# A change to a kernel

A Trainium2 kernel in raw Bass. Each change is traced through the code before it is run; then its result is given, and at the end why.

## The inputs

From the reference program:

~~~python
D_MODEL = 1024
BATCH = 1
SEQ = 256
DEPTH = 1
DEC_BATCH = 8
DEC_SEQ = 1
PAST_LEN = 2048
PAGE_SIZE = 128
N_BRANCH = 4
BR_WIDTH = D_MODEL // 2
N_GROUPS = 4
GROUP_CH = BR_WIDTH // N_GROUPS
CHUNK = 128
CONV_B_WIDTH = 3
POOL_WINDOWS = (2, 4, 8, 16)
POOL_STATE = max(POOL_WINDOWS) - 1
CONF_WIDTH = 31
N_EXPERTS = 64
TOP_K = 8
N_EXPERT_GROUPS = 8
TOPK_GROUPS = 4
D_EXPERT = D_MODEL // 4
D_SHARED = D_EXPERT
ROUTED_SCALE = 2.5
EPS = 1e-6
A_COLS = 2 * BR_WIDTH
B_COLS = 3 * BR_WIDTH
C_COLS = BR_WIDTH
D_COLS = 2 * BR_WIDTH
G_COLS = N_BRANCH * D_MODEL
IN_COLS = A_COLS + B_COLS + C_COLS + D_COLS + G_COLS
IN_SPLITS = (A_COLS, A_COLS + B_COLS, A_COLS + B_COLS + C_COLS, A_COLS + B_COLS + C_COLS + D_COLS)
kernel_name = "hybrid_gated_conv_pool_chunkmlp_moe_decoder_step"
~~~

The reference program's inputs, by name, type and shape:

~~~text
x_prompt: float32 [1, 256, 1024]
x_sample: float32 [8, 1, 1024]
state_conv: float32 [1, 8, 2, 512]
state_pool: float32 [1, 8, 15, 512]
state_conf: float32 [1, 8, 30, 512]
c_prompt: float32 [1, 1024]
c_sample: float32 [8, 1024]
ada_w: float32 [1, 1024, 6144]
ada_b: float32 [1, 6144]
norm1_g: float32 [1, 1024]
norm2_g: float32 [1, 1024]
w_in: float32 [1, 1024, 8192]
sgu_ln_g: float32 [1, 512]
sgu_ln_b: float32 [1, 512]
sgu_w: float32 [1, 4, 128, 128]
sgu_b: float32 [1, 4, 128]
conv_w: float32 [1, 3, 512]
pool_w: float32 [1, 4, 128, 128]
pool_scale: float32 [1, 512]
conf_w: float32 [1, 31, 512]
conf_b: float32 [1, 512]
conf_ln_g: float32 [1, 512]
conf_ln_b: float32 [1, 512]
w_branch: float32 [1, 4, 512, 1024]
w_out: float32 [1, 1024, 1024]
router_w: float32 [1, 1024, 64]
router_bias: float32 [1, 64]
e_gate: float32 [1, 64, 1024, 256]
e_up: float32 [1, 64, 1024, 256]
e_down: float32 [1, 64, 256, 1024]
s_gate: float32 [1, 1024, 256]
s_up: float32 [1, 1024, 256]
s_down: float32 [1, 256, 1024]
final_g: float32 [1024]
~~~

## The kernel

This version passes the check below. Parts that the changes do not touch are left out, as marked.

~~~python
from contextlib import ExitStack
import numpy as np
import concourse.bass as bass
from concourse import mybir
F32 = mybir.dt.float32
F32R = mybir.dt.float32r
I32 = mybir.dt.int32
BF16 = mybir.dt.bfloat16
ALU = mybir.AluOpType
ACT = mybir.ActivationFunctionType
AX = mybir.AxisListType
P = 128
D = 1024
KT = D // P
BR = D // 2
CT = BR // P
SEQ = 256
NS = 8
TOK = SEQ + NS
TILES = [(0, P), (P, P), (2 * P, NS)]
NC_ROWS = NS + 1
HC, HP, HF = 2, 15, 30
NE = 64
NG = 8
TOPG = 4
FE = D // 4
EPS = 1e-6
ROUTED_SCALE = 2.5
BLK = 512
UNIT = BLK // 2
ADA_TILE = 32
ADA_COLS = BLK // 4
RING = 4
NBANK = 8
R_CONFW, R_CONVW, R_CONFB, R_CLNG, R_CLNB, R_PSC, R_N1G, R_ADAB = 0, 31, 34, 35, 36, 37, 38, 40
NPROW = 44
BR_ORDER = (2, 1, 0, 3)
BLOCKS = ([("win", j) for j in (1, 7, 6, 3, 4, 5, 2, 0)]
          + [x for k in BR_ORDER for x in (("win", 8 + 2 * k), ("win", 9 + 2 * k), ("br", k))]
          + [("out", 0), ("out", 1)])
SPLIT = [(kind, j, h) for kind, j in BLOCKS for h in range(2)]
SPLIT_AT = {u: i for i, u in enumerate(SPLIT)}
FIRST_UNIT = SPLIT[0]
K_HALVES = SPLIT[0:2]
FIRST_BRANCH = SPLIT_AT["win", 8 + 2 * BR_ORDER[0], 0]
PER_BRANCH = 6
AHEAD = 4
BEHIND = 3
MIX_JOBS = ((2, 0), (0, 0), (2, 1), (0, 1), (1, 0), (1, 1))
MIX_ORDER = (2, 0, 1)
FINAL_ORDER = (2, 0, 1)
# ... lines 52 to 66 stand in the diff
        elif kind == "win":
            k, half = (j - 8) // 2, (j - 8) % 2
            means = half == 0 and k == BR_ORDER[3]
            out += (["cmean"] if means else []) + [("zg", k, 4 * half + c) for c in range(2)]
            out += (["cvar"] if means else []) + [("zg", k, 4 * half + c) for c in range(2, CT)]
            if half == 0:
                out.append(("ada", 4 + 2 * BR_ORDER.index(k)))
        elif kind == "br":
            n = BR_ORDER.index(j)
            out += [("pr", j, d) for d in range(4)] + [("ada", 5 + 2 * n)] + [("pr", j, d) for d in range(4, KT)]
    for t, j in MIX_JOBS:
        out.append(("mix", t, j))
        if (t, j) == (0, 1):
            out += [("h2T", 2, h) for h in range(2)]
    out += [("h2T", 0, h) for h in range(2)] + ["logit_first"] + [("h2T", MIX_ORDER[-1], h) for h in range(2)]
    out += ["logit", ("shared_gate", 0), "slot", ("shared_up", 0), "order", ("shared_gate", 1), "sort_turn", "sort", ("shared_up", 1), "lists"]
    return out
JOBS = jobs_of_mixer()
JOB = {name: i for i, name in enumerate(JOBS)}
FIRST_BANK = (LIST_BANK - JOB["lists"]) % NBANK
SORT_BANK, LAST_SHARED_BANK = 2, 4
BANK_OF_LATE_JOB = {"sort_turn": SORT_BANK, "sort": SORT_BANK, ("shared_up", 1): LAST_SHARED_BANK}
def banks_of_mixer():
    used = [0] * NBANK
    out = {}
    for name in JOBS:
        b = BANK_OF_LATE_JOB.get(name, (JOB[name] + FIRST_BANK) % NBANK)
        out[name] = b, used[b]
        used[b] += 1
    return out, used
BANK_OF_JOB, USES_OF_BANK = banks_of_mixer()
assert BANK_OF_JOB["order"][0] == SORT_BANK
def bank_of(name):
    return BANK_OF_JOB[name]
def last_job(u, q):
    kind, j, h = u
    if kind == "br":
        return "pr", j, 4 * h + 2 * q + 1
    if kind == "out":
        return "mix", MIX_JOBS[-1][0], j
    if j < 8:
        return "z", j, 2 * h + q
    return "zg", (j - 8) // 2, 4 * (j % 2) + 2 * h + q
BIG = 4096.0
OUTSIDE = 4096.0
CAP = P
ROUNDS = -(-TOK // CAP)
UNROLL = 4
NPARAM = 8
HALF = CAP // 2
QUARTER = CAP // 4
FIXED = 2
GROUPS = NE // UNROLL - 1
LIGHT_GROUPS = 2
FULL_GROUPS = GROUPS - LIGHT_GROUPS
ROWS_OF_JOB = (CAP, QUARTER, HALF, QUARTER)
ROWS_OF_LIGHT_JOB = (QUARTER, HALF, QUARTER, HALF)
ROWS_OF_FIRST_JOB = (CAP, CAP, QUARTER, HALF)
LARGE = FIXED + FULL_GROUPS
OVER_QUARTER = LARGE + FULL_GROUPS + 2 * LIGHT_GROUPS + 1
SHARED_FROM = 3
RANK_SCALE = float(1 << 20)
LAST = NE // UNROLL - 1
SUMS_FROM = SHARED_FROM + 2
SUMMED = LAST - SUMS_FROM
SCATTERED = NE - UNROLL - SUMMED
SUM_STEPS = 12
LAST_ROWS_AT = (0, 0, HALF, QUARTER)
LAST_BANKS = ((5, 6), (0, 1))
SAMPLE_BANK = LIST_BANK
# ... lines 137 to 140 left out
def bass_decoder_step(nc, x_prompt, x_sample, state_conv, state_pool, state_conf, c_prompt, c_sample,
# ... lines 142 to 147 left out
    with ExitStack() as ctx:
# ... lines 149 to 176 left out
        gluP = take(CT * (HF + TOK)).rearrange("p (c t) -> p c t", c=CT)
        zcP = take(CT * (HP + TOK)).rearrange("p (c t) -> p c t", c=CT)
        AT_CGP = used[0]
        cgP = take(CT * (HC + TOK)).rearrange("p (c t) -> p c t", c=CT)
        convH = take(CT * NS * HC).rearrange("p (c s h) -> p c s h", c=CT, h=HC)
        poolH = take(CT * NS * HP).rearrange("p (c s h) -> p c s h", c=CT, h=HP)
        confH = take(CT * NS * HF).rearrange("p (c s h) -> p c s h", c=CT, h=HF)
# ... lines 184 to 192 left out
        AT_LN, AT_SGU = AT_V + 3 * BR, AT_V + 5 * BR
# ... lines 194 to 196 left out
        sgub, poolw, wsT = [mid[:, AT_SGU + n * BR:AT_SGU + (n + 1) * BR].rearrange("p (g q) -> p g q", g=CT) for n in range(3)]
# ... lines 198 to 204 left out
        w00 = sb("w00", [NS, CT])
# ... lines 206 to 233 left out
        wdiag = keys[0:NS, 0, 0:CT * NS].rearrange("p (c s) -> p c s", c=CT)
# ... lines 235 to 253 left out
        hist = mT[:, :, :].rearrange("p k t -> p (k t)")[:, 0:4 * BR].rearrange("p (n c) -> p n c", n=4)
# ... lines 255 to 257 left out
        wsr = bc[:, 0, 0:BR].rearrange("p (g q) -> p g q", g=CT)
# ... lines 259 to 279 left out
        prod = xnf[:, 544:784].rearrange("p (s h) -> p s h", s=NS)
# ... lines 281 to 307 left out
        names = """cnt_ready ld_c ya_ready v_stored row_out rows_spread sh_load ld_mod2 consts tables_zero x2_sq
                   sh_down_load h2_stored up_done down_done shared_done x_xt x_w tokens_in to_token_ready bank3_copied bank4_gated y_high_ready sum_full sum_chain token_step last_sum x_fin x_gated x_added
                   fin_ready out_done pool_chain ld_stage wg_masked states_done w_hi w_lo h2_ready
# ... lines 311 to 318 left out
        S = {n: sem(n) for n in names}
# ... lines 320 to 325 left out
        def await_full(eng, name):
            b, before = bank_of(name)
            eng.wait_ge(bank_full[b], before + 1)
            return psum[:, b, :]
        def free(ins, name):
            return ins.then_inc(bank_free[bank_of(name)[0]], 1)
# ... lines 332 to 419 left out
        def _(sp):
            sp.dma_start(crow[0:NS], c_sample).then_inc(S["ld_c"], 16)
            sp.dma_start(crow[NS:NC_ROWS], c_prompt).then_inc(S["ld_c"], 16)
            def load(dst, src, name):
                sp.dma_start(dst, src).then_inc(S[name], 16)
# ... lines 425 to 427 left out
            def load_parameters():
                load(wsr, sgu_w[0].rearrange("g p q -> p g q"), "ld_stage")
                load(hist[0:NS * HC, 0, :], state_conv[0].rearrange("s h c -> (s h) c"), "ld_stage")
                load(hist[0:NS * HP, 1, :], state_pool[0].rearrange("s h c -> (s h) c"), "ld_stage")
                for a in range(2):
                    load(hist[0:4 * HF, 2 + a, :], state_conf[0, 4 * a:4 * a + 4].rearrange("s h c -> (s h) c"), "ld_stage")
# ... lines 434 to 436 left out
                with nc.allow_non_contiguous_dma(reason="one weight per group"):
                    load(w00[:], sgu_w[0, :, 0, 0:1].rearrange("g a -> a g").to_broadcast([NS, CT]), "ld_param")
# ... lines 439 to 449 left out
            for i, u in enumerate(SPLIT):
# ... lines 451 to 473 left out
            for a, w in enumerate((s_gate, s_up)):
                sp.dma_start(sh_gu[:, :, a, :], w[0].rearrange("(p k) f -> p k f", k=KT)).then_inc(S["sh_load"], 16)
            sp.wait_ge(S["consts"], 2)
            for table in (y_even, y_odd):
                for t0, p, a in ((0, P, 2), (SEQ, NS, 1)):
# ... lines 479 to 530 left out
            def load_added():
                sp.wait_ge(S["x_sc"], 16 * NE * (ROUNDS - 1))
                for t, (t0, n) in enumerate(TILES):
# ... lines 534 to 536 left out
            for m, t in enumerate(FINAL_ORDER):
                t0, n = TILES[t]
                sp.wait_ge(S["fin_ready"], m + 1)
                dst = y_sample[:, 0, :] if t == 2 else y_prompt[0, t0:t0 + n, :]
                sp.dma_start(dst, x_sb[0:n, t, :]).then_inc(S["out_done"], 16)
            sp.wait_ge(S["out_done"], 3 * 16)
        @block.gpsimd
        def _(pool):
# ... lines 545 to 585 left out
            g.memset(gluP[:, :, 0:HF], 0.0)
            g.memset(zcP[:, :, 0:HP], 0.0)
            g.memset(cgP[:, :, 0:HC], 0.0)
# ... lines 589 to 592 left out
            pool.wait_ge(S["ld_stage"], 5 * 16)
            g.affine_select(out=wsr, in_=wsr, compare_op=ALU.is_ge, fill=0.0, base=0,
                            pattern=[[0, CT], [-1, P]], channel_multiplier=1).then_inc(S["wg_masked"], 1)
            with nc.allow_non_contiguous_dma(reason="history rows"):
                g.dma_start(conv_s[0, :, 0:HC - 1, :], state_conv[0, :, 1:HC, :]).then_inc(S["states_done"], 16)
                g.dma_start(pool_s[0, :, 0:HP - 1, :], state_pool[0, :, 1:HP, :]).then_inc(S["states_done"], 16)
                g.dma_start(conf_s[0, :, 0:HF - 1, :], state_conf[0, :, 1:HF, :]).then_inc(S["states_done"], 16)
            def spread(i):
                await_freed(pool, ("ada", 5 + 2 * i))
                if i == 0:
                    await_freed(pool, "wsT")
# ... lines 604 to 607 left out
                g.dma_start(h_table[i:i + 1], mod[NS:NC_ROWS, i * D:(i + 1) * D]).then_inc(S["row_out"], 16)
# ... lines 609 to 614 left out
            for m, t in enumerate(MIX_ORDER):
# ... lines 616 to 685 left out
        def _(pe):
            mm = nc.tensor.matmul
            def claim(name):
                b, before = bank_of(name)
                need(pe, bank_free[b], before)
                return psum[:, b, :]
            def full(ins, name):
                ins.then_inc(bank_full[bank_of(name)[0]], 1)
# ... lines 694 to 704 left out
            def turn(out, src, rows):
                return nc.tensor.transpose(out, src, ident[0:rows, 0:rows])
            pe.wait_ge(S["consts"], 1)
            pe.wait_ge(S["c_silu"], 1)
            out = claim("cT")
            for k in range(KT):
                last = turn(out[:, k * NC_ROWS:(k + 1) * NC_ROWS], crow[:, k * P:(k + 1) * P], NC_ROWS)
            full(last, "cT")
            await_freed(pe, "cT")
            def ada_first(half, pairs):
                if pairs[0] == 0:
                    claim(("ada_first", half))
                out = psum[:, bank_of(("ada_first", half))[0], :]
                for k in range(2 * pairs[0], 2 * pairs[-1] + 2):
# ... lines 719 to 725 left out
                    else:
                        full(last, ("ada_first", half))
            def first_mod_turned(half):
                out = claim(("modT", half))
                for a in range(2):
                    pe.wait_ge(S["first_mod_ready"], 2 * half + a + 1)
                    last = turn(out[:, a * P:(a + 1) * P], first_mod[:, 2 * a + half, :], P)
                full(last, ("modT", half))
            def ada(j):
                pe.wait_ge(ada_full[j % 4], 16 * (j // 4 + 2))
                w = ada_view(j)
                out = claim(("ada", j))
                for k in range(KT):
                    for q in range(4):
                        last = mm(out[q * ADA_TILE:q * ADA_TILE + NC_ROWS, 0:ADA_COLS], cT[:, k, 0:NC_ROWS], w[:, k, q * ADA_COLS:(q + 1) * ADA_COLS],
                                  start=(k == 0), stop=(k == KT - 1), tile_position=(0, q * ADA_TILE))
                full(last, ("ada", j))
            def rows_turned(m):
                out = claim(("hT", m))
                for a in range(2):
                    k = 2 * m + a
                    for t in range(2):
                        last = turn(out[:, a * SEQ + t * P:a * SEQ + (t + 1) * P], xn[:, t, k * P:(k + 1) * P], P)
                full(last, ("hT", m))
            ada_first(0, range(2))
            pe.wait_ge(S["x_norm"], 3)
            for m in range(3):
                rows_turned(m)
            ada_first(0, range(2, 3))
            rows_turned(3)
            out = claim("hT_samples")
            for k in range(KT):
                last = turn(out[:, k * NS:(k + 1) * NS], xn[0:NS, 2, k * P:(k + 1) * P], NS)
            full(last, "hT_samples")
            pe.wait_ge(S["ld_prow"], 9 * 16)
            out = claim("prow0")
            for c in range(CT):
                last = turn(out[:, c * NPROW:(c + 1) * NPROW], prow[:, c * P:(c + 1) * P], NPROW)
            full(last, "prow0")
            ada_first(0, range(3, 4))
            first_mod_turned(0)
            def first_columns(half, cs, ks):
                j = FIRST_UNIT[1]
                w = {c: [x[:, :, (c % 2) * P:(c % 2 + 1) * P] for x in parts("win", j, half, c // 2)] for c in cs}
                if half == 0 and ks[0] == 0:
                    for c in cs:
                        claim(("z", j, c))
                for k in ks:
                    pe.wait_ge(S["h_split"], CT * half + k + 1)
                    for c in cs:
                        last = mm3(psum[:, bank_of(("z", j, c))[0], 0:TOK], [x[:, k, :] for x in w[c]],
                                   [as_r(hT_hi[:, CT * half + k, :]), as_r(hT[:, CT * half + k, :])],
                                   start=(half == k == 0), stop=(half == 1 and k == CT - 1))
                        if half == 1 and k == CT - 1:
                            full(last, ("z", j, c))
                return last
            first_columns(0, (0, 1), range(CT)).then_inc(S["first_half_used"], 1)
            ada_first(1, range(3))
            first_columns(0, (2,), range(CT))
            ada_first(1, range(3, 4))
            first_columns(0, (3,), range(2))
            first_mod_turned(1)
            first_columns(0, (3,), range(2, CT)).then_inc(S["first_half_used"], 1)
            first_columns(1, (0, 1), range(CT))
            first_columns(1, (2, 3), range(CT))
            STATE_AFTER = {("z", 3, 1): ("st_conf", ("z", 6, CT - 1), gluP, SEQ, HF + NS),
                           ("z", 5, 1): ("st_conv", ("z", 4, CT - 1), cgP, SEQ, HC + NS),
                           ("z", 2, 1): ("st_pool", ("z", 5, CT - 1), zcP, SEQ, HP + NS)}
            def columns(j, names, first=0):
                for c, name in enumerate(names, first):
                    if name in STATE_AFTER:
                        state(*STATE_AFTER[name])
                    w = parts("win", j, c // 2, c % 2)
                    out = claim(name)
                    for k in range(KT):
                        last = mm3(out[:, 0:TOK], [x[:, k, :] for x in w], [as_r(hT_hi[:, k, :]), as_r(hT[:, k, :])],
                                   start=(k == 0), stop=(k == KT - 1))
                    full(last, name)
            def state(name, made_of, src, at, n):
                await_freed(pe, made_of)
                out = claim(name)
# ... lines 807 to 826 stand in the diff
                        for c in range(CT):
                            last = turn(out[0:n, c * P:(c + 1) * P], v_cols[:, c, t0:t0 + n], P)
                        full(last, ("vt", t))
            pe.wait_ge(S["v_ready"], 1)
            pe.wait_ge(S["ws_ready"], 1)
            for c in range(CT):
                out = claim(("sg", c))
                for t in range(2):
                    mm(out[:, t * P:(t + 1) * P], v_sb[:, t, c * P:(c + 1) * P], wsT[:, c, :], start=True, stop=True)
                last = mm(out[:, SEQ:TOK], v_sb[0:NS, 2, c * P:(c + 1) * P], wdiag[:, c, :], start=True, stop=True)
                full(last, ("sg", c))
            pe.wait_ge(S["ld_param"], NPARAM * 16)
            pe.wait_ge(S["pooled_ready"], CT)
            for c in range(CT):
                out = claim(("pw", c))
                full(mm(out[:, 0:TOK], poolw[:, c, :], ybr[:, 2, c, :], start=True, stop=True), ("pw", c))
            for n, k in enumerate(BR_ORDER):
                if n == 3:
                    pe.wait_ge(S["dconv_ready"], 1)
                    out = claim("cmean")
                    for c in range(CT):
                        last = mm(out[:, 0:TOK], cmean[:, :], dcv[:, c, :], start=(c == 0), stop=(c == CT - 1))
                    full(last, "cmean")
                columns(8 + 2 * k, [("zg", k, c) for c in range(2)])
                if n == 3:
                    pe.wait_ge(S["sq_ready"], 1)
                    out = claim("cvar")
                    for c in range(CT):
                        last = mm(out[:, 0:TOK], cmean[:, :], tmpT[:, c, :], start=(c == 0), stop=(c == CT - 1))
                    full(last, "cvar")
                columns(8 + 2 * k, [("zg", k, c) for c in range(2, CT)], 2)
                ada(4 + 2 * n)
                columns(9 + 2 * k, [("zg", k, CT + c) for c in range(CT)])
                pe.wait_ge(S["y_split"], n + 1)
                for d in range(KT):
                    if d == CT:
                        ada(5 + 2 * n)
                    w = parts("br", k, d // 4, d // 2 % 2)
                    out = claim(("pr", k, d))
                    at = d % 2 * P
                    for c in range(CT):
                        last = mm3(out[:, 0:TOK], [x[:, c, at:at + P] for x in w], [as_r(y_hi[:, c, :]), as_r(ybr[:, k, c, :])],
                                   start=(c == 0), stop=(c == CT - 1))
                    full(last, ("pr", k, d))
            def turn_h(t):
                t0, n = TILES[t]
                pe.wait_ge(S["h2_ready"], MIX_ORDER.index(t) + 1)
                for h in range(2):
                    out = claim(("h2T", t, h))
                    for k in range(4 * h, 4 * h + 4):
                        last = turn(out[:, (k % 4) * n:(k % 4 + 1) * n], xn[0:n, t, k:D:KT], n)
                    full(last, ("h2T", t, h))
            def mix(t, j, h, ks):
                t0, n = TILES[t]
                w = parts("out", j, h)
                out = psum[0:n, bank_of(("mix", t, j))[0], h * UNIT:(h + 1) * UNIT].rearrange("p (q n) -> p q n", q=2)
                for k in ks:
                    if (t, j, h) == (2, 0, 0):
                        pe.wait_ge(S["m_split"], k + 1)
                    last = mm3(out, [as_r(m_hi[:, k, t0:t0 + n]), as_r(mT[:, k, t0:t0 + n])], [x[:, k] for x in w], start=(k == 0), stop=(k == KT - 1))
                return last
            for t in MIX_ORDER:
                claim(("mix", t, 0))
            for ks in (range(CT), range(CT, KT)):
                for t in MIX_ORDER:
                    mix(t, 0, 0, ks)
            for t, j in MIX_JOBS:
                if j:
                    claim(("mix", t, j))
                    mix(t, j, 0, range(KT))
                full(mix(t, j, 1, range(KT)), ("mix", t, j))
# ... lines 898 to 906 left out
            out = claim("logit_first")
            logits(out, MIX_ORDER[0], range(KT))
            await_freed(pe, ("h2T", MIX_ORDER[1], 1))
            full(logits(out, MIX_ORDER[1], range(KT)), "logit_first")
            turn_h(MIX_ORDER[2])
            out = claim("logit")
# ... lines 913 to 915 left out
            full(last, "logit")
            def shared_product(name, a, j, ks=range(KT)):
                if ks[0] == 0:
                    claim((name, j))
# ... lines 920 to 922 left out
                if ks[-1] == KT - 1:
                    full(last, (name, j))
# ... lines 925 to 927 left out
            out = claim("slot")
# ... lines 929 to 940 left out
            full(last, "slot")
            shared_product("shared_up", 1, 0, range(6, KT))
            def order_of_experts():
                pe.wait_ge(S["sort_rank"], 1)
                out = claim("order")
                full(mm(out[:, 0:NE], expert[:, :], to_job[:, 0, :], start=True, stop=True), "order")
            def turn_for_sort():
                pe.wait_ge(S["sort_in"], 1)
                out = claim("sort_turn")
                for t in range(3):
                    last = turn(out[:, t * P:(t + 1) * P], slot_gate[:, t].rearrange("p a e -> p (a e)"), P)
                full(last, "sort_turn")
            def sort():
                await_freed(pe, "sort_turn")
                out = claim("sort")
                for t in range(3):
                    last = mm(out[:, t * P:(t + 1) * P], slot_gate_T[:, t, :], to_job[:].rearrange("p a e -> p (a e)"), start=True, stop=True)
                full(last, "sort")
# ... lines 959 to 970 left out
            claim("lists")
# ... lines 972 to 991 left out
            def turn_rows(i, j):
# ... lines 993 to 996 left out
                for k in range(KT):
                    last = turn(psum[:, 5 + k // 4, (k % 4) * P:(k % 4 + 1) * P], xg[j][:, k:D:KT], P)
# ... lines 999 to 1019 left out
            def turn_act(i, j):
# ... lines 1021 to 1023 left out
                if rows_used(i, j) == QUARTER:
                    turn(psum[:, 2, 0:P], act[:, j % 2, 0:P], P).then_inc(S["tact_done"], 1)
                    return
                for h in range(2):
                    last = turn(psum[:, 2, h * P:(h + 1) * P], act[:, j % 2, h:FE:2], P)
# ... lines 1029 to 1102 left out
            def last_sums():
# ... lines 1104 to 1108 left out
                for h in range(2):
                    mm(psum[SAMPLE_TILE * h:SAMPLE_TILE * h + NS, SAMPLE_BANK, :], ident[0:NS, 0:NS], fin_y[0:NS, 2, h * BLK:(h + 1) * BLK],
# ... lines 1111 to 1168 left out
            def extra(r, e, n):
# ... lines 1170 to 1175 left out
                for k in range(KT):
                    last = turn(psum[:, 5 + k // 4, (k % 4) * P:(k % 4 + 1) * P], xg[0][:, k:D:KT], P)
# ... lines 1178 to 1184 left out
                for h in range(2):
                    last = turn(psum[:, 2, h * P:(h + 1) * P], act[:, 0, h:FE:2], P)
# ... lines 1187 to 1194 left out
        def _(ac):
# ... lines 1196 to 1200 left out
            def load(dst, src, name):
                ac.dma_start(dst, src).then_inc(S[name], 16)
            F = nc.scalar.activation
            load(x_sb[:, 0:2, :], x_prompt[0].rearrange("(t p) d -> p t d", p=P), "ld_x")
            load(x_sb[0:NS, 2, :], x_sample[:, 0, :], "ld_x")
# ... lines 1206 to 1214 left out
            def row_norm(src_sem, value, done):
                ac.wait_ge(src_sem, value)
                for t, (t0, n) in enumerate(TILES):
# ... lines 1218 to 1246 left out
            for m in range(KT // 2):
                b = await_full(ac, ("hT", m))
                free(F(hT[:, 2 * m:2 * m + 2, 0:SEQ], b[:, :].rearrange("p (a t) -> p a t", a=2), ACT.Copy), ("hT", m))
            b = await_full(ac, "hT_samples")
            free(F(hT[:, :, SEQ:TOK], b[:, 0:KT * NS].rearrange("p (k s) -> p k s", k=KT), ACT.Copy), "hT_samples")
            await_freed(ac, "hT_samples")
            ac.sem_inc(S["h_raw"], 1)
            for half in range(2):
                split_until(2 * half + 1)
                ac.wait_ge(S["g1_ready"], half + 1)
                for k in range(4 * half, 4 * half + 4):
                    await_freed(ac, ("hT", k // 2))
                    F(hT[:, k, 0:SEQ], hT[:, k, 0:SEQ], ACT.Identity, scale=G1[:, k, NS:NC_ROWS], bias=S1[:, k, NS:NC_ROWS]).then_inc(S["h_prompt"], 1)
# ... lines 1260 to 1263 left out
            def z_out(j, func, dst, reader):
                for c in range(CT):
# ... lines 1266 to 1269 left out
                    free(F(dst(c), b[:, 0:TOK], func), ("z", j, c))
                    if c == 0 and j == 3:
                        state_rows("st_conf", st_conf, HF, conf_p, conf_s)
                    if c == 0 and j == 5:
                        state_rows("st_conv", st_conv, HC, conv_p, conv_s)
            def state_rows(name, rows, h, prompt, sample):
                b = await_full(ac, name)
                free(F(rows[0:h + NS, :], b[0:h + NS, :], ACT.Copy), name)
                await_freed(ac, name)
                ac.dma_start(prompt[0, 0], rows[0:h, :]).then_inc(S["st_stored"], 16)
                ac.dma_start(sample[0, :, h - 1, :], rows[h:h + NS, :]).then_inc(S["st_stored"], 16)
# ... lines 1281 to 1291 left out
            ac.dma_start(chunk_v_s[0, :, 0, :], v_sb[0:NS, 2, :]).then_inc(S["v_stored"], 16)
            z_out(5, ACT.Copy, lambda c: zcP[:, c, HP:], None)
            for c in range(CT):
                while_pe_on("win", 2, c // 2, c % 2)
                if c == 1:
                    state_rows("st_pool", st_pool, HP, pool_p, pool_s)
# ... lines 1298 to 1311 left out
            for n, k in enumerate(BR_ORDER):
# ... lines 1313 to 1317 left out
                for d in range(KT):
# ... lines 1319 to 1322 left out
                    free(F(sg[:, d, :], b[:, 0:TOK], ACT.Sigmoid), ("zg", k, d))
                    if n == 3 and d == 1:
                        b = await_full(ac, "cvar")
                        free(F(stat[:, 0, :], b[:, 0:TOK], ACT.Sqrt, bias=epsc[:, 0:1]), "cvar")
# ... lines 1327 to 1337 left out
            def h2_out(t):
                t0, n = TILES[t]
                for h in range(2):
                    b = await_full(ac, ("h2T", t, h))
                    free(F(hT[:, 4 * h:4 * h + 4, t0:t0 + n], b[:, 0:4 * n].rearrange("p (k c) -> p k c", k=4), ACT.Copy), ("h2T", t, h))
            for m, t in enumerate(MIX_ORDER):
# ... lines 1344 to 1350 left out
            def scores(name, tiles):
# ... lines 1352 to 1355 left out
                free(last, name)
# ... lines 1357 to 1359 left out
            def shared_silu(j):
                b = await_full(ac, ("shared_gate", j))
                free(F(sh_silu[:, j, :], b[:, 0:TOK], ACT.Silu), ("shared_gate", j))
# ... lines 1363 to 1404 left out
            def raw_out(j):
                e = UNROLL * LAST + j
                n, a, rows = rows_used(LAST, j), min(j, 1), rows_of_last(j)
# ... lines 1408 to 1410 left out
                if n == QUARTER:
                    for q in range(4):
# ... lines 1413 to 1417 left out
                        last = F(raw_rows[rows, a, q * FE:(q + 1) * FE], psum[q * n:(q + 1) * n, b, at:at + FE], ACT.Copy)
                else:
                    F(raw_rows[rows, a, 0:BLK], psum[CAP - n:CAP, 3, :], ACT.Copy).then_inc(S["bank3_copied"], 1)
                    ac.wait_ge(S["down_done"], 2 * e + 2)
                    ac.wait_ge(S["bank4_gated"], j + 1)
                    last = F(raw_rows[rows, a, BLK:D], psum[0:n, 4, :], ACT.Copy)
# ... lines 1424 to 1458 left out
            for m, t in enumerate(FINAL_ORDER):
# ... lines 1460 to 1464 left out
        def _(ve):
# ... lines 1466 to 1483 left out
            free(V.tensor_copy(cT[:, :, 0:NC_ROWS], b[:, 0:KT * NC_ROWS].rearrange("p (k r) -> p k r", k=KT)), "cT")
# ... lines 1485 to 1502 left out
            def ada_out(j):
# ... lines 1504 to 1507 left out
                free(last, ("ada", j))
            def by_column(row):
                return prm[:, :, row].unsqueeze(2).to_broadcast([P, CT, NC_ROWS])
            def first_mod_out(half):
                if half == 0:
                    b = await_full(ve, "prow0")
                    free(V.tensor_copy(prm[:].rearrange("p c r -> p (c r)"), b[:, 0:CT * NPROW]), "prow0")
# ... lines 1515 to 1521 left out
                free(V.tensor_tensor(shift, b[:, 0], by_column(R_ADAB + half), ALU.add), ("ada_first", half))
                free(V.tensor_tensor(gain, b[:, 1], by_column(R_ADAB + 2 + half), ALU.add), ("modT", half))
# ... lines 1524 to 1529 left out
            def h_samples(k):
                if k == 0:
                    ve.wait_ge(S["h_raw"], 1)
                link(V.tensor_tensor(hT[:, k, SEQ:TOK], hT[:, k, SEQ:TOK], G1[:, k, 0:NS], ALU.mult))
                V.tensor_tensor(hT[:, k, SEQ:TOK], hT[:, k, SEQ:TOK], S1[:, k, 0:NS], ALU.add).then_inc(S["h_ready"], 1)
            ve.wait_ge(S["x_sq"], 1)
            link(V.reciprocal(st[:, :, 2], st[:, :, 1]))
            for t, (t0, n) in enumerate(TILES):
# ... lines 1538 to 1541 left out
                for k in range(CT * half, CT * half + CT):
                    h_samples(k)
                    if k % CT:
                        h_low(k - 1)
                h_low(CT * half + 3)
                lows_until(2 * half + 2)
            def v_stats(t):
                n = TILES[t][1]
                b = await_full(ve, ("vt", t))
                link(V.bn_stats(bns[0:n, t, 0:6], b[0:n, :]))
                return V.bn_aggr(st[0:n, t, 4:6], bns[0:n, t, 0:6])
            def v_scaled(t):
                n = TILES[t][1]
                free(V.tensor_scalar(v_sb[0:n, t, :], psum[0:n, bank_of(("vt", t))[0], :], st[0:n, t, 4:5], st[0:n, t, 7:8], ALU.subtract, ALU.mult), ("vt", t))
            def v_affine(t, a, op):
                n = TILES[t][1]
                return V.tensor_tensor(v_sb[0:n, t, :], v_sb[0:n, t, :], lnv[0:n, a, :], op)
            def sample_conv(c):
                w = prm[:, c, R_CONFW:R_CONFW + HF].unsqueeze(1).to_broadcast([P, NS, HF])
                link(V.tensor_tensor(prod, confH[:, c, :, :], w, ALU.mult))
                link(V.tensor_reduce(dcv[:, c, SEQ:], prod, AX.X, ALU.add))
                link(V.scalar_tensor_tensor(dcv[:, c, SEQ:], gluP[:, c, HF + SEQ:], col(c, R_CONFW + HF), dcv[:, c, SEQ:], ALU.mult, ALU.add))
                mark(V.tensor_scalar(dcv[:, c, SEQ:], dcv[:, c, SEQ:], col(c, R_CONFB), None, ALU.add))
            short = [0] * CT
            def short_taps(h):
                for c in range(CT):
                    w = col(c, R_CONVW + h)
                    past = convH[:, c, :, h] if h < HC else cgP[:, c, HC + SEQ:]
                    if h == 0:
                        V.tensor_scalar(ybr[:, 1, c, 0:SEQ], cgP[:, c, 0:SEQ], w, None, ALU.mult)
                        short[c] = mark(V.tensor_scalar(ybr[:, 1, c, SEQ:], past, w, None, ALU.mult))
                    else:
                        ve.wait_ge(S["dve_chain"], short[c])
                        V.scalar_tensor_tensor(ybr[:, 1, c, 0:SEQ], cgP[:, c, h:h + SEQ], w, ybr[:, 1, c, 0:SEQ], ALU.mult, ALU.add)
                        short[c] = mark(V.scalar_tensor_tensor(ybr[:, 1, c, SEQ:], past, w, ybr[:, 1, c, SEQ:], ALU.mult, ALU.add))
            def pooled(c):
                win = 2 << c
                await_freed(ve, ("z", 5, c))
                src = zcP[:, c, :]
                for r in range(c + 1):
                    d = 1 << r
                    dst = sums[:, r % 2, :]
                    link(V.tensor_tensor(dst[:, 2 * d - 1:HP + SEQ], src[:, 2 * d - 1:HP + SEQ], src[:, d - 1:HP + SEQ - d], ALU.add))
                    src = dst
                own = zcP[:, c, HP:HP + SEQ]
                V.scalar_tensor_tensor(ybr[:, 2, c, win - 1:SEQ], src[:, HP + win - 1:HP + SEQ], 1.0 / win, own[:, win - 1:], ALU.mult, ALU.subtract)
                link(V.tensor_tensor(src[:, HP:HP + win - 1], src[:, HP:HP + win - 1], rc[:, 0:win - 1], ALU.mult))
                V.tensor_tensor(ybr[:, 2, c, 0:win - 1], src[:, HP:HP + win - 1], own[:, 0:win - 1], ALU.subtract)
                new = zcP[:, c, HP + SEQ:]
                part = prod[:, :, 0]
                if win > 2:
                    link(V.tensor_reduce(part, poolH[:, c, :, HP - win + 1:HP], AX.X, ALU.add))
                else:
                    link(V.tensor_copy(part, poolH[:, c, :, HP - 1]))
                link(V.tensor_tensor(part, part, new, ALU.add))
                V.scalar_tensor_tensor(ybr[:, 2, c, SEQ:], part, 1.0 / win, new, ALU.mult, ALU.subtract).then_inc(S["pooled_ready"], 1)
            taps = [0] * CT
            def conf_taps(h):
                for c in range(CT):
                    w = col(c, R_CONFW + h)
                    if h == 0:
                        taps[c] = mark(V.tensor_scalar(dcv[:, c, 0:SEQ], gluP[:, c, 0:SEQ], w, col(c, R_CONFB), ALU.mult, ALU.add))
                    else:
                        ve.wait_ge(S["dve_chain"], taps[c])
                        taps[c] = mark(V.scalar_tensor_tensor(dcv[:, c, 0:SEQ], gluP[:, c, h:h + SEQ], w, dcv[:, c, 0:SEQ], ALU.mult, ALU.add))
            for c in range(CT):
                while_pe_on("win", 1, c // 2, c % 2)
            ve.wait_ge(S["ld_param"], NPARAM * 16)
            for c in range(CT):
                last = V.tensor_scalar(wdiag[:, c, :], ident[0:NS, 0:NS], w00[:, c:c + 1], None, ALU.mult)
# ... lines 1612 to 1625 stand in the diff
            for c in range(CT):
                b = await_full(ve, ("z", 6, c))
# ... lines 1628 to 1633 stand in the diff
                    for t in range(3):
                        last = v_scaled(t)
            for c in range(CT):
                while_pe_on("win", 3, c // 2, c % 2)
                if c < 3:
                    await_freed(ve, ("vt", c))
                    link(v_affine(c, 0, ALU.mult))
                    last = v_affine(c, 1, ALU.add)
                if c == 2:
                    last.then_inc(S["v_ready"], 1)
            await_freed(ve, ("z", 6, CT - 1))
            for c in range(CT):
                b = await_full(ve, ("z", 4, c))
                await_freed(ve, ("z", 3, c))
                free(V.tensor_tensor(cgP[:, c, HC:], b[:, 0:TOK], tmpT[:, c, :], ALU.mult), ("z", 4, c))
                while_pe_on("win", 4, c // 2, c % 2)
                sample_conv(c)
            await_freed(ve, ("z", 4, CT - 1))
            for c in range(CT):
                while_pe_on("win", 5, c // 2, c % 2)
                if c <= HC:
                    short_taps(c)
            for c in range(CT):
                b = await_full(ve, ("z", 2, c))
                ve.wait_ge(S["dve_chain"], short[c])
                free(V.tensor_tensor(ybr[:, 1, c, :], b[:, 0:TOK], ybr[:, 1, c, :], ALU.mult), ("z", 2, c))
                while_pe_on("win", 2, c // 2, c % 2)
                if c < 2:
                    pooled(c)
            for c in range(CT):
                while_pe_on("win", 0, c // 2, c % 2)
                if c < 2:
                    pooled(2 + c)
            for c in range(CT):
                b = await_full(ve, ("sg", c))
                V.tensor_tensor(ybr[:, 0, c, 0:SEQ].rearrange("p (t q) -> p t q", t=2), b[:, 0:SEQ].rearrange("p (t q) -> p t q", t=2),
                                sgub[:, c:c + 1, :].to_broadcast([P, 2, P]), ALU.add)
                free(V.tensor_scalar(ybr[:, 0, c, SEQ:], b[:, SEQ:TOK], sgub[:, c, 0:1], None, ALU.add), ("sg", c))
                await_freed(ve, ("sg", c))
                await_freed(ve, ("z", 0, c))
                V.tensor_tensor(ybr[:, 0, c, :], ybr[:, 0, c, :], tmpT[:, c, :], ALU.mult).then_inc(S["ya_ready"], 1)
            for c in range(CT):
                b = await_full(ve, ("pw", c))
                free(V.tensor_scalar(ybr[:, 2, c, :], b[:, 0:TOK], col(c, R_PSC), None, ALU.mult), ("pw", c))
            def merged_low(q):
                d = 2 * q
                ve.wait_ge(S["m_hi_ready"], q + 1)
                V.tensor_tensor(as_r(mT[:, d:d + 2, :]), mT[:, d:d + 2, :], as_r(m_hi[:, d:d + 2, :]).bitcast(F32), ALU.subtract).then_inc(S["m_split"], 2)
            next_tap = [0]
            def more_taps(n):
                for h in range(next_tap[0], next_tap[0] + n):
                    conf_taps(h)
                next_tap[0] += n
            for n, k in enumerate(BR_ORDER):
                if n == 3:
                    b = await_full(ve, "cmean")
                    free(V.tensor_tensor(dcv[:, :, :], dcv[:, :, :], b[:, 0:TOK].unsqueeze(1).to_broadcast([P, CT, TOK]), ALU.subtract), "cmean")
                for d in range(KT):
                    while_pe_on("win", 8 + 2 * k + d // 4, d // 2 % 2, d % 2)
                    if n < 3:
                        more_taps(1)
                    if d == (5 if n == 3 else 2):
                        ve.wait_ge(S["y_hi_ready"], n + 1)
                        V.tensor_tensor(as_r(ybr[:, k]), ybr[:, k], as_r(y_hi).bitcast(F32), ALU.subtract).then_inc(S["y_split"], 1)
                    if n == 3 and d == 2:
                        await_freed(ve, "cvar")
                        link(V.reciprocal(stat[:, 1, :], stat[:, 0, :]))
                        V.tensor_tensor(dcv[:, :, :], dcv[:, :, :], stat[:, 1:2, :].to_broadcast([P, CT, TOK]), ALU.mult).then_inc(S["dn_ready"], 1)
                    if d == 3:
                        if n == 0:
                            ve.wait_ge(S["ld_mod2"], 16)
                        ada_out(4 + 2 * n)
                        if n in (1, 2):
                            more_taps(1)
                if n in (1, 2):
# ... lines 1709 to 1712 left out
                for d in range(KT):
# ... lines 1714 to 1716 left out
                    free(V.tensor_tensor(to[:, d, :], b[:, 0:TOK], sg[:, d, :], ALU.mult), ("pr", k, d))
# ... lines 1718 to 1724 left out
                    if n:
                        await_freed(ve, ("pr", k, d))
                        ins = V.tensor_tensor(mT[:, d - 1:d + 1, :], mT[:, d - 1:d + 1, :], sg[:, d - 1:d + 1, :], ALU.add)
# ... lines 1728 to 1735 left out
            assert next_tap[0] == HF + 1
# ... lines 1737 to 1739 left out
            for t, j in MIX_JOBS:
# ... lines 1741 to 1744 left out
                free(V.tensor_tensor(xn[0:n, t, a], b[0:n, :], rows_of(0, t, n, a.start, a.stop), ALU.mult), ("mix", t, j))
# ... lines 1746 to 1809 left out
            def take_counts():
                b = psum[:, bank_of("slot")[0], :]
                V.tensor_reduce(cnt_f[:, 0:1], b[:, 3 * NE:4 * NE], AX.X, ALU.max)
                free(V.scalar_tensor_tensor(keys[:, 0, :], b[:, 3 * NE:4 * NE], float(NE), key_bias[:], ALU.mult, ALU.add), "slot")
# ... lines 1814 to 1849 left out
            def rows_beyond():
                for rows, places in ((HALF, LARGE), (QUARTER, OVER_QUARTER)):
                    link(V.tensor_scalar(keys[:, 1, :], keys[:, 0, :], float(NE * (rows + 1)) - 0.5, None, ALU.is_gt))
# ... lines 1853 to 1886 left out
            def gated_out(j):
                e = UNROLL * LAST + j
                n, a, rows = rows_used(LAST, j), min(j, 1), rows_of_last(j)
                ve.wait_ge(S["down_done"], 2 * e + 2)
                ve.wait_ge(S["scattered"], 16 * (SCATTERED if j else scattered_before(LAST, 0, 1)))
                def gate(c0, c1, p0, bank, at=0):
                    return V.tensor_tensor(y_rows[rows, a, c0:c1], psum[p0:p0 + n, bank, at:at + c1 - c0], bc[p0:p0 + n, 3, c0:c1], ALU.mult)
# ... lines 1894 to 1921 left out
            def rows_to_tokens():
                ve.wait_ge(S["lst_ready"], NE)
                V.tensor_copy(token_of[:, 0:1], idx[:, 0, :])
                for j in range(1, UNROLL):
                    rows = rows_of_last(j)
                    at = rows.start % HALF
                    last = V.tensor_copy(token_of[rows, 1:2], idx[at:at + rows_used(LAST, j), j, :])
# ... lines 1929 to 1952 left out
            def order_out():
                b = await_full(ve, "order")
                free(V.tensor_copy(order_i[:], b[0:1, 0:NE]), "order")
            def sort_back():
                b = await_full(ve, "sort_turn")
                free(V.tensor_copy(slot_gate_T.rearrange("p t c -> p (t c)"), b[:, 0:3 * P]), "sort_turn")
            def sort_out():
# ... lines 1960 to 1962 left out
                free(V.tensor_tensor(rest, b[:, :, 1, :], tab_job[:, :, :, 2], ALU.subtract), "sort")
# ... lines 1964 to 2011 left out
            def shared_act(j):
                b = await_full(ve, ("shared_up", j))
                await_freed(ve, ("shared_gate", j))
                free(V.tensor_tensor(sh_actT[:, j, :], b[:, 0:TOK], sh_silu[:, j, :], ALU.mult), ("shared_up", j))
# ... lines 2016 to 2044 left out
            def shift_smaller():
# ... lines 2046 to 2048 left out
                for a, b, kinds in ((0, LIGHT_GROUPS, ROWS_OF_LIGHT_JOB), (LIGHT_GROUPS, GROUPS, ROWS_OF_JOB)):
                    for j, rows in enumerate(kinds):
                        last = V.tensor_scalar(by_job[:, :, a:b, j], by_job[:, :, a:b, j], float(CAP - rows), None, ALU.add)
# ... lines 2052 to 2068 left out
            def add_extra():
                ve.wait_ge(S["x_fin"], 3 * 16)
                for t, (t0, n) in enumerate(TILES):
# ... lines 2072 to 2077 left out
            for m, t in enumerate(FINAL_ORDER):
# ... lines 2079 to 2094 left out
            for m, t in enumerate(FINAL_ORDER):
# ... lines 2096 to 2104 left out
_OUTS = [(1, SEQ, D), (NS, 1, D), (1, 1, HC, BR), (1, 1, HP, BR), (1, 1, HF, BR),
         (1, NS, HC, BR), (1, NS, HP, BR), (1, NS, HF, BR), (1, NS, 1, BR)]
def kernel(**inputs):
# ... lines 2108 to 2115 left out
    for i, shape in enumerate(_OUTS):
# ... lines 2117 to 2123 left out
~~~

## The check

Each version is built for the chip and then run in the instruction-level simulator with its race detector on. The run must end, and the outputs must be finite and agree with the reference within bounds. A version can fail by a data race, a semaphore race, a deadlock, NaN or inf, wrong values, a read of memory that it has not written, or a refusal by the build. The simulator fills memory that was never written with NaN and refuses most reads of bytes that still belong to an earlier tile.

## Change 1, to the kernel above

~~~diff
--- before.py
+++ after.py
@@ -52,15 +52,16 @@
 X2_AT = {t: MIX_JOBS.index((t, 1)) + 1 for t in MIX_ORDER}
 LIST_BANK = 7
 STATE_BEHIND = {3: ["st_conf"], 5: ["st_conv"], 2: ["st_pool"]}
+PARAMETER_JOBS = ["wsT"] + [("hist", n) for n in range(4)]
 def jobs_of_mixer():
     out = ["cT", ("ada_first", 0)] + [("hT", m) for m in range(KT // 2)] + ["hT_samples", "prow0", ("modT", 0)]
     for kind, j in BLOCKS:
         if kind == "win" and j < 8:
-            out += [("z", j, 0)] + STATE_BEHIND.get(j, []) + [("z", j, c) for c in range(1, CT)]
+            out += [("z", j, 0)] + STATE_BEHIND.get(j, []) + [("z", j, 1)] + (PARAMETER_JOBS if j == 6 else []) + [("z", j, c) for c in range(2, CT)]
             if j == 1:
                 out += [("ada_first", 1), ("modT", 1)]
             if j == 7:
-                out += ["wsT"] + [("hist", n) for n in range(4)] + [("vt", t) for t in range(3)]
+                out += [("vt", t) for t in range(3)]
             if j == 0:
                 out += [("sg", g) for g in range(CT)]
                 out += [("pw", g) for g in range(CT)]
@@ -807,20 +808,24 @@
                 for c in range(CT):
                     last = turn(out[0:n, c * P:(c + 1) * P], src[:, c, at:at + n], P)
                 full(last, name)
+            def parameters_turned():
+                pe.wait_ge(S["wg_masked"], 1)
+                out = claim("wsT")
+                for c in range(CT):
+                    last = turn(out[:, c * P:(c + 1) * P], wsr[:, c, :], P)
+                full(last, "wsT")
+                pe.wait_ge(S["ld_stage"], 5 * 16)
+                for n, rows in enumerate((NS * HC, NS * HP, 4 * HF, 4 * HF)):
+                    out = claim(("hist", n))
+                    for c in range(CT):
+                        last = turn(out[:, c * rows:(c + 1) * rows], hist[0:rows, n, c * P:(c + 1) * P], rows)
+                    full(last, ("hist", n))
             for j in (7, 6, 3, 4, 5, 2, 0):
-                columns(j, [("z", j, c) for c in range(CT)])
+                columns(j, [("z", j, c) for c in range(2)])
+                if j == 6:
+                    parameters_turned()
+                columns(j, [("z", j, c) for c in range(2, CT)], 2)
                 if j == 7:
-                    pe.wait_ge(S["wg_masked"], 1)
-                    out = claim("wsT")
-                    for c in range(CT):
-                        last = turn(out[:, c * P:(c + 1) * P], wsr[:, c, :], P)
-                    full(last, "wsT")
-                    pe.wait_ge(S["ld_stage"], 5 * 16)
-                    for n, rows in enumerate((NS * HC, NS * HP, 4 * HF, 4 * HF)):
-                        out = claim(("hist", n))
-                        for c in range(CT):
-                            last = turn(out[:, c * rows:(c + 1) * rows], hist[0:rows, n, c * P:(c + 1) * P], rows)
-                        full(last, ("hist", n))
                     await_freed(pe, ("z", 1, CT - 1))
                     for t, (t0, n) in enumerate(TILES):
                         out = claim(("vt", t))
@@ -1612,14 +1617,15 @@
             last.then_inc(S["ws_ready"], 1)
             for c in range(CT):
                 while_pe_on("win", 7, c // 2, c % 2)
-            b = await_full(ve, "wsT")
-            free(V.tensor_copy(wsT.rearrange("p g q -> p (g q)"), b[:, :]), "wsT")
-            for n, (dst, rows) in enumerate(((convH.rearrange("p c s h -> p c (s h)"), NS * HC),
-                                             (poolH.rearrange("p c s h -> p c (s h)"), NS * HP),
-                                             (confH[:, :, 0:4, :].rearrange("p c s h -> p c (s h)"), 4 * HF),
-                                             (confH[:, :, 4:8, :].rearrange("p c s h -> p c (s h)"), 4 * HF))):
-                b = await_full(ve, ("hist", n))
-                free(V.tensor_copy(dst, b[:, 0:CT * rows].rearrange("p (c r) -> p c r", c=CT)), ("hist", n))
+            def parameters_out():
+                b = await_full(ve, "wsT")
+                free(V.tensor_copy(wsT.rearrange("p g q -> p (g q)"), b[:, :]), "wsT")
+                for n, (dst, rows) in enumerate(((convH.rearrange("p c s h -> p c (s h)"), NS * HC),
+                                                 (poolH.rearrange("p c s h -> p c (s h)"), NS * HP),
+                                                 (confH[:, :, 0:4, :].rearrange("p c s h -> p c (s h)"), 4 * HF),
+                                                 (confH[:, :, 4:8, :].rearrange("p c s h -> p c (s h)"), 4 * HF))):
+                    b = await_full(ve, ("hist", n))
+                    free(V.tensor_copy(dst, b[:, 0:CT * rows].rearrange("p (c r) -> p c r", c=CT)), ("hist", n))
             for t in range(3):
                 last = v_stats(t)
             last.then_inc(S["v_mean"], 1)
@@ -1628,6 +1634,8 @@
                 await_freed(ve, ("z", 7, c))
                 free(V.tensor_tensor(gluP[:, c, HF:], b[:, 0:TOK], tmpT[:, c, :], ALU.mult), ("z", 6, c))
                 while_pe_on("win", 6, c // 2, c % 2)
+                if c == 1:
+                    parameters_out()
                 if c == 2:
                     ve.wait_ge(S["v_std"], 1)
                     link(V.reciprocal(st[:, :, 7], st[:, :, 6]))
~~~

### Trace

1. The diff, hunk by hunk.
   - Job list: `PARAMETER_JOBS` (`wsT` and four `hist`) is placed between `("z", 6, 1)` and `("z", 6, 2)`. They leave the spot after `("z", 7, 3)`, where only the three `vt` jobs remain. This alters the PSUM bank numbers and use counts of those jobs.
   - PE: `parameters_turned()` holds the old turns with their waits on `wg_masked` and `ld_stage`. It is called between the two halves of `columns(6, ...)`. Every block of the loop now calls `columns` twice, with first 0 and first 2.
   - VectorE: the copies of `wsT` and `hist` become `parameters_out()`, and the direct run before `v_stats` goes.
   - VectorE: `parameters_out()` is called in the `("z", 6, c)` loop at c = 1, after `while_pe_on`.

2. Question: does the PE claim in the order of the list? The list for j = 7 gives z7 0 to 3, then vt 0 to 2. PE runs `columns` for 0, 1, then for 2, 3, then the `vt` loop. For j = 6 the list gives z6 0, z6 1, wsT, hist 0 to 3, z6 2, z6 3, and PE does the same. For j = 3, `STATE_AFTER` is keyed on `("z", 3, 1)`, which lies in the first call, so `st_conf` is still claimed between z3 0 and z3 1, as `STATE_BEHIND` lists it. The second call's `enumerate(names, first)` gives c = 2, 3, so `c // 2` is 1 and `c % 2` is 0, 1: the right weight parts. Order and parts agree.

3. Bank numbers. Counting JOBS: cT 0, ada_first 0 at 1, hT 2 to 5, hT_samples 6, prow0 7, modT 0 at 8, z1 9 to 12, ada_first 1 at 13, modT 1 at 14, z7 15 to 18. After the change, vt 0 to 2 are 19 to 21, z6 0 is 22, z6 1 is 23, wsT 24, hist 0 to 3 are 25 to 28, z6 2 is 29, z6 3 is 30. The bank is `(JOB[name] + FIRST_BANK) % NBANK` for all of these, since `BANK_OF_LATE_JOB` names only late jobs. Two jobs eight apart share a bank. The list keeps its length, so FIRST_BANK keeps its value.

4. What each claim needs. `claim` does `need(pe, bank_free[b], before)`, where before is the number of earlier uses of that bank; the body of `need` is left out, but its arguments are a semaphore and a count. Each job named in this step is freed once, through `free(ins, name)`.
   - wsT, 24, needs z7 1 (16) freed.
   - hist 0, 25, needs z7 2 (17).
   - hist 1, 26, needs z7 3 (18).
   - hist 2, 27, needs vt 0 (19).
   - hist 3, 28, needs vt 1 (20).
   - z6 2, 29, needs vt 2 (21).
   The z7 frees come from `z_out` on ScalarE, `free(F(dst(c), ...), ("z", j, c))`, with nothing here that depends on the parameters.

5. Question: when is vt 0 freed? The free is in `v_scaled`: `free(V.tensor_scalar(v_sb[0:n, t, :], psum[...], ...), ("vt", t))`. `v_stats` only reads the bank and does not free it. `v_scaled` is called in the z6 loop under `if c == 2:`, after `ve.wait_ge(S["v_std"], 1)` and the reciprocal. Before that, iteration c = 2 begins with `b = await_full(ve, ("z", 6, c))`, which waits for job 29 to be filled.

6. Run VectorE by hand. It does v_stats for 0, 1, 2 and increments `v_mean`. At c = 0 it awaits job 22, writes gluP, frees. At c = 1 it awaits job 23, writes gluP, frees, then enters `parameters_out()`. There it awaits job 24, copies, frees; awaits job 25, copies, frees; awaits job 26, copies, frees; then awaits job 27 (hist 2). Everything from v_scaled on lies behind that wait, because VectorE's queue is in order (the Trainium skill's PSUM page states strict FIFO for it).

7. Run PE by hand. After z7 it fills vt 0 to 2, then z6 0 and z6 1. In `parameters_turned()` it fills wsT, hist 0 and hist 1, whose banks ScalarE has freed. At hist 2 `claim` waits for vt 0's bank to be freed. PE fills hist 2 only after that wait, and z6 2 later still.

8. So PE at job 27 waits for the free of job 19, and VectorE, which alone frees job 19, waits for job 27 to be full. Could another engine free that bank's count in excess? That bank's frees are one per job, in claim order, and the earlier jobs on it are 3 (hT 1) and 11 (z1 2), both freed once. The count stands one below `before` and no printed line adds another. The wait cannot be met.

9. Check against the passing order, to see that the count is not a misreading. There wsT was 19, hist 20 to 23, vt 24 to 26, z6 27 to 30. The next users of the vt banks were 32 to 34, all after z6 2 at 29, so PE could fill z6 2 and VectorE could reach v_scaled. The old order therefore had no such loop; moving five jobs between vt and z6 2 pulls the reuse of vt 0 ahead of its release.

10. Remaining places. The waits on `wg_masked` and on `ld_stage` at 80 travel with the turns, so wsr and hist are loaded before they are read. `ws_ready` is incremented after wdiag, before the wsT copy, in both versions. The PE's read of wsT by `sg` comes after the claim of job 32, which needs the free of job 24, so that copy would be ordered. `spread(0)` on GpSimd awaits `wsT` freed before its later work, and its text did not move. In the stretch before the stall, VectorE writes wsT and the convH and poolH areas under the same names as before; their readers, `sample_conv`, `short_taps` and `pooled`, come later on the same queue. Nothing earlier in the run is seen to break.

11. Weighing: the circular wait between PE's claim of hist 2 and VectorE's await of hist 2 does not depend on timing, as both queues reach those lines on every schedule. It comes before any output could be compared. The forecast is that the run stops with PE and VectorE waiting on each other at the third history block.

Verdict before the run: it deadlocks (chance of passing: 3 in 100).

### Result

The version deadlocked.

~~~text
DeadlockException: Deadlock detected!
simulate(): machine quiescent with 25 timeline(s) still parked — deadlock:
  core 0 I-109: parked on SemWait { wait: SyncWait { sync_type: semaphore, id: 107, ant_name: Some("bank_full7"), wait_mode: sem_ge_imm, wait_value: Some(4), wait_reg: None }, receive_overhead_ns: 0 }
  core 0 I-1575: parked on SemWait { wait: SyncWait { sync_type: semaphore, id: 112, ant_name: Some("bank_free4"), wait_mode: sem_ge_imm, wait_value: Some(3), wait_reg: None }, receive_overhead_ns: 29 }
  core 0 I-6476: parked on SemWait { wait: SyncWait { sync_type: semaphore, id: 106, ant_name: Some("bank_full6"), wait_mode: sem_ge_imm, wait_value: Some(4), wait_reg: None }, receive_overhead_ns: 8 }
[cut]
~~~

## Trying a fix

Step 8 found it: bank_free4 at 3 is the claim of ("hist", 2). bank_full6 and bank_full7 at 4 count ("z", 6, 2) and ("z", 6, 3); the list is cut. A repair must free vt before parameters_out; moving all behind ("z", 6, 2) keeps v_std's place.

~~~diff
--- before.py
+++ after.py
@@ -58,5 +58,5 @@
     for kind, j in BLOCKS:
         if kind == "win" and j < 8:
-            out += [("z", j, 0)] + STATE_BEHIND.get(j, []) + [("z", j, 1)] + (PARAMETER_JOBS if j == 6 else []) + [("z", j, c) for c in range(2, CT)]
+            out += [("z", j, 0)] + STATE_BEHIND.get(j, []) + [("z", j, c) for c in range(1, 3)] + (PARAMETER_JOBS if j == 6 else []) + [("z", j, c) for c in range(3, CT)]
             if j == 1:
                 out += [("ada_first", 1), ("modT", 1)]
@@ -822,8 +822,8 @@
                     full(last, ("hist", n))
             for j in (7, 6, 3, 4, 5, 2, 0):
-                columns(j, [("z", j, c) for c in range(2)])
+                columns(j, [("z", j, c) for c in range(3)])
                 if j == 6:
                     parameters_turned()
-                columns(j, [("z", j, c) for c in range(2, CT)], 2)
+                columns(j, [("z", j, c) for c in range(3, CT)], 3)
                 if j == 7:
                     await_freed(pe, ("z", 1, CT - 1))
@@ -1635,6 +1635,4 @@
                 free(V.tensor_tensor(gluP[:, c, HF:], b[:, 0:TOK], tmpT[:, c, :], ALU.mult), ("z", 6, c))
                 while_pe_on("win", 6, c // 2, c % 2)
-                if c == 1:
-                    parameters_out()
                 if c == 2:
                     ve.wait_ge(S["v_std"], 1)
@@ -1642,4 +1640,5 @@
                     for t in range(3):
                         last = v_scaled(t)
+                    parameters_out()
             for c in range(CT):
                 while_pe_on("win", 3, c // 2, c % 2)
~~~

Now ("z", 6, 2) is job 24 and needs only job 16 freed. VectorE then runs v_scaled, freeing jobs 19 to 21, which the claims of hist 1 to 3 at 27 to 29 need, before it awaits the parameters. Job 30 needs job 22, long freed. The list keeps its length and FIRST_BANK. The remaining risk is a left-out ScalarE line that ties v_std to ("z", 6, 3); that looks unlikely. Chance of passing: 82 in 100.

The patched version passed the check.

The run confirms that the cycle is gone and that `v_std` is reached before `("z", 6, 3)`, which the forecast had guessed from left-out lines; the patched version was not run on a chip. "A repair must free vt before parameters_out" is too strong: in the order of change 1 `wsT` and the first two `hist` jobs reuse no `vt` bank, and in the patched order `wsT` and the first `hist` job reuse none. The patch cures the fault, at the price of turns one column later than the change set them.

## Why change 1 failed

The rule that decides is in the code: a claim waits until every earlier job of its bank is freed, so the engine that frees such a job has to do so before it awaits the claiming job or any job that the PE fills after it. In change 1 the await of `("z", 6, 2)` ahead of `v_scaled` would have closed the loop even without `parameters_out()`. In the passing kernel the `vt` banks were not claimed again before `("z", 6, 2)`, so `v_scaled` could run. The Trainium skill's PSUM page states a strict FIFO for VectorE and program order for matmuls, so a chip would hang as well (not run).

The trace in hindsight. The forecast was right. Steps 5 to 8 decided it and hold: the free of job 19 lies behind VectorE's await of job 27, and the claim of job 27 needs that free. Step 10 is loose in one place: it names `sample_conv` among the readers of what the parameter copies write before the stall, but the history which that function reads is `confH`, which only the third and fourth `hist` jobs would have filled. Step 4 relied on `need`, whose body is left out, and the message confirms a wait for at least the count. The printed part of the message shows the PE's half of the loop; VectorE's await of `("hist", 2)`, `bank_full4` at 4, is not among its lines and rests on the printed code. The `z7` frees of steps 4 and 7 rest partly on left-out ScalarE lines, and the place of the stall fits them. The patched version keeps most of the move: the five jobs still stand inside block 6, now before its last column.

To carry over. When jobs move within a rotating bank order, recount which earlier job each one displaces. Check that the consumer which frees that job does so before it waits on the moved job or on any job that the claiming engine fills later.
